# A change to a kernel

A Trainium2 kernel in Tile. Each change is traced through the code before it is run; then its result is given, and at the end why.

## The inputs

From the reference program:

~~~python
D_MODEL = 1024
BATCH = 1
SEQ = 512
DEPTH = 2
CTX_LEN = 256
GRID_W = 64
EPS = 1e-6
N_MOD = 9
D_FF = 2816
FNET_GROUPS = 4
FNET_GROUP_DIM = 128
FNET_DIM = FNET_GROUPS * FNET_GROUP_DIM
NA_HEADS = 8
NA_HEAD_DIM = 64
NA_DIM = NA_HEADS * NA_HEAD_DIM
NA_KH = 8
NA_KW = 16
AB_IN_DIM = FNET_DIM + 3 * NA_DIM
AB_OUT_DIM = FNET_DIM + NA_DIM
MLA_HEADS = 8
MLA_NOPE = 128
MLA_ROPE = 64
MLA_V = 128
MLA_Q_RANK = 384
MLA_KV_RANK = 128
MLA_IN_DIM = MLA_Q_RANK + MLA_KV_RANK + MLA_ROPE
ROPE_BASE = 10000.0
Q_BLOCK = 128
N_EVEN = (DEPTH + 1) // 2
N_ODD = DEPTH // 2
kernel_name = "hybrid_fnet_natten_mla_macaron_dit"
_drawn_inputs = setup_inputs
def setup_inputs(seed: int = 0) -> dict:
    key = jax.random.key(seed)
    ks = jax.random.split(key, 24)
    f32 = jnp.float32
    def nrm(k, shape, std):
        return jax.random.normal(k, shape, f32) * std
    return {
        "x": nrm(ks[0], (BATCH, SEQ, D_MODEL), 1.0),
        "c": nrm(ks[1], (BATCH, D_MODEL), 1.0),
        "ctx": nrm(ks[2], (BATCH, CTX_LEN, D_MODEL), 1.0),
        "c_ctx": nrm(ks[3], (D_MODEL,), 1.0),
        "ada_w": nrm(ks[4], (DEPTH, D_MODEL, N_MOD * D_MODEL), 0.5 * D_MODEL ** -0.5),
        "ada_b": nrm(ks[5], (DEPTH, N_MOD * D_MODEL), 0.02),
        "norm_g": 1.0 + nrm(ks[6], (DEPTH, 3, D_MODEL), 0.02),
        "ffn_w_gate": nrm(ks[7], (DEPTH, 2, D_MODEL, D_FF), D_MODEL ** -0.5),
        "ffn_w_up": nrm(ks[8], (DEPTH, 2, D_MODEL, D_FF), D_MODEL ** -0.5),
        "ffn_w_down": nrm(ks[9], (DEPTH, 2, D_FF, D_MODEL), D_FF ** -0.5),
        "ab_w_in": nrm(ks[10], (N_EVEN, D_MODEL, AB_IN_DIM), D_MODEL ** -0.5),
        "ab_rpb": nrm(ks[11], (N_EVEN, NA_HEADS, 2 * NA_KH - 1, 2 * NA_KW - 1), 0.1),
        "ab_w_out": nrm(ks[12], (N_EVEN, AB_OUT_DIM, D_MODEL), AB_OUT_DIM ** -0.5),
        "mla_w_in": nrm(ks[13], (N_ODD, D_MODEL, MLA_IN_DIM), D_MODEL ** -0.5),
        "mla_g_q": 1.0 + nrm(ks[14], (N_ODD, MLA_Q_RANK), 0.02),
        "mla_g_kv": 1.0 + nrm(ks[15], (N_ODD, MLA_KV_RANK), 0.02),
        "mla_w_uq": nrm(ks[16], (N_ODD, MLA_Q_RANK, MLA_HEADS * (MLA_NOPE + MLA_ROPE)), MLA_Q_RANK ** -0.5),
        "mla_w_uk": nrm(ks[17], (N_ODD, MLA_KV_RANK, MLA_HEADS * MLA_NOPE), MLA_KV_RANK ** -0.5),
        "mla_w_uv": nrm(ks[18], (N_ODD, MLA_KV_RANK, MLA_HEADS * MLA_V), MLA_KV_RANK ** -0.5),
        "mla_w_o": nrm(ks[19], (N_ODD, MLA_HEADS * MLA_V, D_MODEL), (MLA_HEADS * MLA_V) ** -0.5),
        "final_g": 1.0 + nrm(ks[20], (D_MODEL,), 0.02),
    }
def setup_inputs(seed=0):
    import zlib
    import numpy as np
    out = dict(_drawn_inputs(seed))
    spreads = {}
    factors = {'ctx': 2.76,
     'norm_g': 8.0,
     'ab_rpb': 8.0,
     'mla_g_q': 8.0,
     'mla_g_kv': 8.0,
     'final_g': 2.956}
    for name, (base, spread) in spreads.items():
        noise = np.random.default_rng([zlib.crc32(name.encode()), seed]).standard_normal(out[name].shape)
        drawn = base * np.exp(spread * noise) if base else spread * noise
        out[name] = __import__('jax').numpy.asarray(drawn.astype(out[name].dtype))
    for name, factor in factors.items():
        out[name] = (out[name] * factor).astype(out[name].dtype)
    return out
~~~

## The kernel

This version passes the check below. Parts that the changes do not touch are left out, as marked.

~~~python
from contextlib import ExitStack, contextmanager
import numpy as np
import concourse.bass as bass
import concourse.tile as tile
from concourse import mybir
from concourse.masks import make_identity
F32 = mybir.dt.float32
F32R = mybir.dt.float32r
AF = mybir.ActivationFunctionType
ALU = mybir.AluOpType
AX = mybir.AxisListType
P = 128
D = 1024
KD = D // P
SEQ = 512
CTX = 256
T = SEQ + CTX
FF = 2816
NF = FF // P
EPS = 1e-6
NEG = -1e30
LAT = (0, SEQ, 0)
CTXG = (SEQ, CTX, 1)
BOTH = (LAT, CTXG)
HALVES = ((0, 256, 0), (256, 256, 0))
NH = 260
NC = 130
def _program(tc, A, stages=None):
    nc = tc.nc
    es = ExitStack()
    PS = bass.MemoryType.PSUM
    def pool(name, bufs, stack=es, **kw):
        return stack.enter_context(tc.tile_pool(name=name, bufs=bufs, **kw))
# ... lines 34 to 40 left out
    def psum_scope(**tags):
        with ExitStack() as st:
            old = dict(psum)
            for tag, bufs in tags.items():
                psum[tag] = pool("ps_" + tag, bufs, st, space=PS)
            yield
            psum.clear()
            psum.update(old)
    def bgt():
        return psum["bg"].tile([P, 1024], F32, name="bg")
    def smt(tag="sm"):
        return psum[tag].tile([P, 512], F32, name=tag)
    ident = const.tile([P, P], F32, name="ident")
    make_identity(nc, ident)
    ones = const.tile([P, P], F32, name="ones")
    nc.vector.memset(ones, 1.0)
    eps = const.tile([P, 1], F32, name="eps")
    nc.vector.memset(eps, EPS)
    def cload(name, shape):
        t = const.tile(shape, F32, name="c_" + name)
        nc.scalar.dma_start(t, A[name])
        return t
# ... lines 63 to 68 left out
    sc = const.tile([P, KD, 2], F32, name="sc")
    nc.scalar.activation(sc, cond, AF.Silu)
    def make_sel(p):
        sel = p.tile([P, KD, 4, 32], F32R, name="sel")
        nc.vector.memset(sel.bitcast(F32), 0.0)
        for q in range(4):
            nc.scalar.copy(sel[:, :, q, 0:2], sc)
            nc.vector.tensor_tensor(sel[:, :, q, 2:4], sc, sel[:, :, q, 0:2].bitcast(F32), op=ALU.subtract)
        return sel
    onesel = const.tile([P, 2, 4, 32], F32R, name="onesel")
# ... lines 79 to 82 left out
    for k in range(KD):
        xk.append(const.tile([P, T], F32, name=f"x{k}"))
    def xload(k, g):
        sl = slice(g[0], g[0] + g[1])
        nc.sync.dma_start(xk[k][:, sl], A["xT"][k][:, sl])
    mod = [[const.tile([P, KD, 2], F32, name=f"mod{l}_{m}") for m in range(9)] for l in range(2)]
    amul = [[const.tile([P, KD, 2], F32, name=f"am{l}_{j}") for j in range(3)] for l in range(2)]
    def split(hi, lo, src, eng=None):
        nc.scalar.copy(hi, src)
        (eng or nc.vector).tensor_tensor(lo, src, hi.bitcast(F32), op=ALU.subtract)
    def wsplit(src, cols=512):
        hi = wp.tile([P, 512], F32R, name="whi")
        lo = wp.tile([P, 512], F32R, name="wlo")
        split(hi[:, :cols], lo[:, :cols], src)
        return hi, lo
    def wraw(src, ring=None):
        w = (ring or w32p).tile([P, 512], F32, name="w32")
        w = w[:, :src.shape[-1]]
        nc.sync.dma_start(w, src)
        return w
    def wload(src, ring=None):
        cols = src.shape[-1]
        out = []
        for c in range(0, cols, 512):
            n = min(512, cols - c)
            out.append(wsplit(wraw(src[:, c:c + n], ring), n))
        return out
    def wcols(w, c0, n=P):
        t, o = divmod(c0, 512)
        return [z[:, o:o + n] for z in w[t]]
    def mod_done(l, m):
        j, kind = divmod(m, 3)
        if kind == 1:
            nc.vector.scalar_tensor_tensor(amul[l][j], mod[l][m], 1.0, ng[:, 3 * l + j],
                                           op0=ALU.add, op1=ALU.mult)
        if kind == 2 and j != 1:
            nc.vector.tensor_scalar(mod[l][m], mod[l][m], 0.5, None, op0=ALU.mult)
    def mod_spread(l, m, ps, ncol, tpool, half=None):
        cols = 1024 if half is None else 512
        k0 = 4 * (half or 0)
        ks = slice(k0, k0 + cols // P)
        t = tpool.tile([P, cols], F32, name="gt", bufs=1)
# ... lines 125 to 135 left out
    def gemv_first(sel, tpool, ring):
        for m in (1, 0):
            ps = bgt()
            for k in range(KD):
                w = wload(A["ada_w"][0, k * P:(k + 1) * P, m * D:(m + 1) * D], ring=ring)
                xload(k, LAT if m == 1 else CTXG)
                st_ = sel[:, k].rearrange("p a b -> p (a b)")
                for half in range(2):
                    c = slice(half * 512, (half + 1) * 512)
                    nc.tensor.matmul(ps[:, c], st_, w[half][0], start=(k == 0), stop=False)
                    nc.tensor.matmul(ps[:, c], st_, w[half][1], start=False, stop=(k == KD - 1))
            mod_spread(0, m, ps, 4, tpool)
    def graw(src, p):
        w = p.tile([P, 512], F32, name="gw", bufs=2)
        nc.sync.dma_start(w, src)
        return w
    def gemv(l, m, acc_pool):
        for half in range(2):
            cols = slice(m * D + half * 512, m * D + (half + 1) * 512)
            acc = [acc_pool.tile([P, 512], F32, name=f"gacc{v}", bufs=1) for v in range(2)]
            for k in range(KD):
                w = graw(A["ada_w"][l, k * P:(k + 1) * P, cols], acc_pool)
                for v in range(2):
                    if k == 0:
                        nc.vector.tensor_scalar(acc[v], w, sc[:, k, v:v + 1], None, op0=ALU.mult)
                    else:
                        nc.vector.scalar_tensor_tensor(acc[v], w, sc[:, k, v:v + 1], acc[v],
                                                       op0=ALU.mult, op1=ALU.add)
                if k < KD - 1:
                    yield
            ps = smt("nr")
            for v in range(2):
                hi, lo = wsplit(acc[v])
                st_ = onesel[:, v].rearrange("p a b -> p (a b)")
                nc.tensor.matmul(ps, st_, hi, start=(v == 0), stop=False)
                nc.tensor.matmul(ps, st_, lo, start=False, stop=(v == 1))
            mod_spread(l, m, ps, 2, acc_pool, half)
            yield
    def gemv_pe(l, m, acc_pool, sel):
        for half in range(2):
            cols = slice(m * D + half * 512, m * D + (half + 1) * 512)
            ps = smt("nr")
            for k in range(KD):
                hi, lo = wsplit(graw(A["ada_w"][l, k * P:(k + 1) * P, cols], acc_pool))
                st_ = sel[:, k].rearrange("p a b -> p (a b)")
                nc.tensor.matmul(ps, st_, hi, start=(k == 0), stop=False)
                nc.tensor.matmul(ps, st_, lo, start=False, stop=(k == KD - 1))
                if k < KD - 1:
                    yield
            mod_spread(l, m, ps, 4, acc_pool, half)
            yield
    def rms_rows(srcs, n, dim, np_, adder=None, tag="sm"):
        adder = adder or nc.vector
        acc = np_.tile([P, 512], F32, name="acc", bufs=2)
        for i, s in enumerate(srcs):
            if i == 0:
                nc.scalar.activation(acc[:, :n], s, AF.Square)
            else:
                sq = np_.tile([P, 512], F32, name="sq", bufs=2)
# ... lines 195 to 200 left out
        st = tiny.tile([P, 12], F32, name="st")
# ... lines 202 to 209 left out
        dg = np_.tile([P, 512], F32, name="dg", bufs=1)
# ... lines 211 to 215 left out
    def norm(l, j, groups, hh, hl, np_):
        a = amul[l][j]
        sh = mod[l][3 * j]
        def one(t0, n, v, tag):
            with tc.high_priority(offset=400):
                pb = rms_rows([xk[k][:, t0:t0 + n] for k in range(KD)], n, D, np_, nc.gpsimd, tag)
            for k in range(KD):
                s = slice(t0, t0 + n)
                tmp = np_.tile([P, 512], F32, name="tmp", bufs=2)
                nc.vector.scalar_tensor_tensor(tmp[:, :n], xk[k][:, s], a[:, k, v:v + 1], pb[:, :n],
                                               op0=ALU.mult, op1=ALU.mult)
                hi, lo = hx(hh, k, t0, n), hx(hl, k, t0, n)
                nc.scalar.activation(hi, tmp[:, :n], AF.Identity, bias=sh[:, k, v:v + 1])
                nc.vector.scalar_tensor_tensor(lo, tmp[:, :n], sh[:, k, v:v + 1], hi.bitcast(F32),
                                               op0=ALU.add, op1=ALU.subtract)
        for i, (t0, n, v) in enumerate(groups):
            one(t0, n, v, "sm" if i else "nr")
    def mm3(out, whi, wlo, xhi, xlo, first=True, last=True, more=False):
        nc.tensor.matmul(out, whi, xhi, start=first, stop=False, skip_group_check=more)
        nc.tensor.matmul(out, whi, xlo, start=False, stop=False, skip_group_check=more)
        nc.tensor.matmul(out, wlo, xhi, start=False, stop=last, skip_group_check=more)
    def proj(outs, wts, hh, hl, groups, group_major=False):
        both = list(zip(outs, wts))
        if group_major:
            order = [(k, groups[0], b) for k in range(KD) for b in both]
            order += [(k, g, b) for g in groups[1:] for b in both for k in range(KD)]
        else:
            order = [(k, g, b) for k in range(KD) for g in groups for b in both]
        for k, (t0, n, v), (ps, w) in order:
            mm3(ps[:, t0:t0 + n], *wcols(w, k * P), hx(hh, k, t0, n), hx(hl, k, t0, n),
                k == 0, k == KD - 1)
    def down(acts, wts, gate, groups, ds=range(KD)):
        na = len(acts)
        for d in ds:
            pd = [smt() for _ in groups]
            for p, (t0, n, v) in zip(pd, groups):
                s = slice(t0, t0 + n)
                for i in range(na):
                    mm3(p[:, :n], *wcols(wts[i], d * P), acts[i][0][:, s], acts[i][1][:, s],
                        i == 0, i == na - 1)
                nc.vector.scalar_tensor_tensor(xk[d][:, s], p[:, :n], gate[:, d, v:v + 1], xk[d][:, s],
                                               op0=ALU.mult, op1=ALU.add)
    def hpool(stack):
        hp = [pool(f"hp{g}", 1, stack) for g in range(2)]
        out = []
        for z in "hl":
            out.append([[hp[g].tile([P, n], F32R, name=f"h{z}{g}{k}") for k in range(KD)]
                        for g, n in enumerate((SEQ, CTX))])
        return out
    def hx(h, k, t0, n):
        return h[0][k][:, t0:t0 + n] if t0 < SEQ else h[1][k][:, t0 - SEQ:t0 - SEQ + n]
    def wnorm(l, j, groups, nh, hp, cp, np_):
        a = amul[l][j]
        sh = mod[l][3 * j]
        B = {nm: ([hp.tile([P, nh], F32R, name=f"{nm}h{k}") for k in range(4)], [None] * 4)
             for nm in ("B11", "B21", "B22", "T1", "T2", "T3", "T4")}
        raw = {}
        def stage(name, k, kk, c0, c1, t0, v, pb, o=0):
            if (name, k) not in raw:
                raw[name, k] = (cp.tile([P, nh], F32, name="c") if name == "B21" else
                                hp.tile([P, nh], F32, name=f"r{name}{k}"))
            dst = raw[name, k][:, o:o + c1 - c0]
            nc.vector.scalar_tensor_tensor(dst, xk[kk][:, c0:c1], a[:, kk, v:v + 1], pb[:, c0 - t0:c1 - t0],
                                           op0=ALU.mult, op1=ALU.mult)
            nc.scalar.activation(dst, dst, AF.Identity, bias=sh[:, kk, v:v + 1])
        def block(name, k, src, home=None):
            tag = f"r{home}{k}" if home else f"{name}l{k}"
            B[name][1][k] = hp.tile([P, nh], F32R, name=f"{name}l{k}", tag=tag)
            split(B[name][0][k], B[name][1][k], raw[src, k])
        def sub(eng, k, dst, x, y):
            eng.tensor_tensor(raw[dst, k], raw[x, k], raw[y, k], op=ALU.subtract)
        def rms(t0, n, v, tag):
            with tc.high_priority(offset=400):
                return rms_rows([xk[k][:, t0:t0 + n] for k in range(KD)], n, D, np_, nc.gpsimd, tag)
        (t0, n, v), (t1, n1, v1) = groups
        pb = rms(t0, n, v, "nr")
        for h, nm in enumerate(("B11", "B21")):
            for k in range(4):
                stage(nm, k, 4 * h + k, 0, nh, 0, v, pb)
                block(nm, k, nm)
        if n > nh:
            for h, nm in enumerate(("B12", "B22")):
                for k in range(4):
                    stage(nm, k, 4 * h + k, nh, n, 0, v, pb)
        pb = rms(t1, n1, v1, "sm")
        for k in range(4):
            stage("B12", k, k, t1, t1 + n1, t1, v1, pb, t1 - nh)
            stage("B22", k, 4 + k, t1, t1 + n1, t1, v1, pb, t1 - nh)
            block("B22", k, "B22")
            sub(nc.vector, k, "B11", "B12", "B11")
            sub(nc.gpsimd, k, "B12", "B22", "B12")
            sub(nc.vector, k, "B22", "B22", "B11")
            block("T1", k, "B11")
        for k in range(4):
            sub(nc.gpsimd, k, "B21", "B21", "B22")
        for k in range(4):
            block("T2", k, "B22", "B11")
        for k in range(4):
            block("T3", k, "B12", "B22")
        for k in range(4):
            block("T4", k, "B21", "B12")
        return B
    def ffn(l, s, groups, parts, mods=(), first=False):
        n_all = sum(g[1] for g in groups)
        nh = n_all // 2
        np2 = NF // 2
        wi = 2 * l + s
        gate = mod[l][6 * s + 2]
        halves = (slice(0, nh), slice(nh, 2 * nh))
        with ExitStack() as st:
            if first:
                with ExitStack() as s0:
                    gemv_first(make_sel(pool("selp", 1, s0)), pool("g0", 1, s0), pool("ring", 14, s0))
            ap = pool("ap", 4, st, side="right")
            hp = pool("hp", 1, st)
            sp = pool("sp", 2, st)
            cp = pool("cp", 8, st)
            with ExitStack() as s0:
                B = wnorm(l, 2 * s, parts, nh, hp, cp, pool("np", 1, s0, side="right"))
            gs = ExitStack()
            if first:
                sel = make_sel(pool("selp", 1, gs, side="right"))
            gp = [pool("gp", 1, gs, side="right")]
            acts = {}
            def steps():
                if first:
                    yield from gemv_pe(l, 2, gp[0], sel)
                    gs.close()
                    gp[0] = pool("gp", 1, gs, side="right")
                for (l_, m_) in mods:
                    yield from gemv(l_, m_, gp[0])
            pump = steps()
            total = 2 * KD * (len(mods) + first)
            rate = total / (14.0 * (np2 - 2))
            done = [0.0]
            live = []
            def tick(n=1.0):
                if not live:
                    return
                done[0] += n * rate
                while done[0] >= 1:
                    next(pump, None)
                    done[0] -= 1
            class Mat:
                def __init__(self, kind, j, mate=None):
                    self.kind, self.j, self.mate = kind, j, mate
                    a11, a12 = self.load(0)
                    self.src = {1: a11, 2: a12, 3: a12, 6: a11}
                    self.xy = bgt()
                    self.X, self.Y = self.xy[:, 0:nh], self.xy[:, 512:512 + nh]
                    self.c, self.val, self.did = {}, {}, set()
                def load(self, i):
                    src = A["ffn_gu"][wi, self.kind, 2 * self.j + i]
                    return [wraw(src[:, t * 512:(t + 1) * 512]) for t in range(2)]
                def sums(self):
                    a21, a22 = self.load(1)
                    s1 = sp.tile([P, 512], F32, name="s")
                    nc.gpsimd.tensor_tensor(s1, a21, a22, op=ALU.add)
                    nc.gpsimd.tensor_tensor(a21, self.src[1], a21, op=ALU.subtract)
                    self.src.update({4: a22, 5: s1, 7: a21})
                def ctile(self):
                    return cp.tile([P, nh], F32, name="c")
                def product(self, p):
                    if p == 5:
                        self.sums()
                    w = [wsplit(self.src[p])]
                    if p == 5:
                        nc.gpsimd.tensor_tensor(self.src[6], self.src[5], self.src[6], op=ALU.subtract)
                    if {2, 5} <= self.did | {p} and p in (2, 5):
                        nc.gpsimd.tensor_tensor(self.src[3], self.src[3], self.src[6], op=ALU.subtract)
                    if p == 2:
                        self.Z = smt()[:, 0:nh]
                    out = {1: self.X, 5: self.Y, 2: self.Z if p == 2 else None, 6: self.X, 3: self.Y,
                           7: self.X, 4: self.X}[p]
                    hh, hl = B[{1: "B11", 2: "B21", 3: "B22", 4: "T4", 5: "T1", 6: "T2", 7: "T3"}[p]]
                    for k in range(4):
                        mm3(out, *wcols(w, k * P), hh[k], hl[k], k == 0 and p in (1, 2, 5), k == 3, p in (3, 4, 6, 7))
                    self.did.add(p)
                    if p in (1, 5, 6):
                        self.c[p] = self.ctile()
                        nc.scalar.copy(self.c[p], out)
                    if p == 2:
                        self.combine(0, 1, self.Z)
                    if p in (3, 6) and {3, 6} <= self.did:
                        self.combine(1, 6, self.Y)
                    if p == 7:
                        self.combine(3, 5, self.X)
                    if p == 4:
                        self.ready(2, self.X)
                    tick()
                def combine(self, q, p, ps):
                    nc.vector.tensor_tensor(self.c[p], ps, self.c[p], op=ALU.add)
                    self.ready(q, self.c[p])
                def ready(self, q, v):
                    if self.kind == 0:
                        g = v if q != 2 else self.ctile()
                        nc.scalar.activation(g, v, AF.Silu)
                        self.val[q] = g
                        return
                    i = 2 * self.j + q // 2
                    if i not in acts:
                        acts[i] = (ap.tile([P, T], F32R, name="ah"), ap.tile([P, T], F32R, name="al"))
                    ah, al = [t[:, halves[q % 2]] for t in acts[i]]
                    a32 = self.mate.val[q]
                    nc.vector.tensor_tensor(a32, a32, v, op=ALU.mult)
                    split(ah, al, a32)
            def dw(fs):
                out = [[] for _ in fs]
                for t in range(2):
                    for o, i in zip(out, fs):
                        o.append(wsplit(wraw(A["ffn_d"][wi, i][:, t * 512:(t + 1) * 512])))
                return out
            def D_(fs):
                down([acts[i] for i in fs], dw(fs), gate, groups)
                for i in fs:
                    del acts[i]
            g = Mat(0, 0)
            u = Mat(1, 0, g)
            for ps in ((1, 2), (5, 6, 3), (7,), (4,)):
                for m in (g, u):
                    for p in ps:
                        m.product(p)
            prev = None
            live.append(1)
            for j in range(1, np2):
                g = Mat(0, j)
                g.product(1)
                if prev:
                    prev.product(4)
                g.product(5)
                for p in (2, 6, 3, 7):
                    g.product(p)
                u = Mat(1, j, g)
                u.product(1)
                g.product(4)
                if j % 2 == 0 and j < np2 - 1:
                    D_(range(2 * j - 4, 2 * j))
                for p in (5, 2, 6, 3, 7):
                    u.product(p)
                prev = u
            for _ in pump:
                pass
            gs.close()
            fs = list(range(2 * (np2 - 3), NF))
            D_(fs[:2])
            u.product(4)
            ws = dw(fs[2:])
            for g_ in parts:
                down([acts[i] for i in fs[2:]], ws, gate, (g_,))
    def fnet():
        dq = [[dram.tile([P, T], F32, name=f"dq{c}_{i}") for i in range(2)] for c in range(4)]
        dk = [[dram.tile([P, T], F32, name=f"dk{c}_{i}") for i in range(2)] for c in range(4)]
        st = ExitStack()
        ap = pool("ap", 4, st, side="right")
        vst = ExitStack()
        a_acts = []
        with ExitStack() as s1:
            np_ = pool("np", 1, s1)
            hh, hl = hpool(s1)
            norm(0, 1, BOTH, hh, hl, np_)
            with ExitStack() as s2:
                tb = pool("tb", 1, s2)
                ft = pool("ft", 1, s2)
                qp = pool("qp", 1, s2)
                cdh = tb.tile([P, 256], F32R, name="cdh")
                cdl = tb.tile([P, 256], F32R, name="cdl")
                cnh = tb.tile([P, 4, 2, NH], F32R, name="cnh")
                cnl = tb.tile([P, 4, 2, NH], F32R, name="cnl")
                cch = tb.tile([P, 2, 2, NC], F32R, name="cch")
                ccl = tb.tile([P, 2, 2, NC], F32R, name="ccl")
                def tload(hi, lo, src):
                    cols = src.shape[-1]
                    for c in range(0, cols, 416):
                        z = slice(c, min(c + 416, cols))
                        split(hi[:, z], lo[:, z], wraw(src[:, z]), nc.gpsimd)
                def tables():
                    tload(cdh, cdl, A["t_cd"])
                    tload(cnh.rearrange("p t a b -> p (t a b)"), cnl.rearrange("p t a b -> p (t a b)"), A["t_cn"])
                    tload(cch.rearrange("p t a b -> p (t a b)"), ccl.rearrange("p t a b -> p (t a b)"), A["t_cc"])
                def project(cs, group_major=False):
                    w = [wload(A["ab_in"][c]) for c in cs]
                    p = [bgt() for _ in cs]
                    proj(p, w, hh, hl, BOTH, group_major)
                    return p
                def qk(c, which, pq=None):
                    if pq is None:
                        pq, = project([4 + 4 * which + c])
                    qh = qp.tile([P, T], F32R, name="qh")
                    ql = qp.tile([P, T], F32R, name="ql")
                    if which == 0:
                        nc.scalar.activation(qh, pq[:, :T], AF.Copy, scale=0.125)
                        nc.vector.scalar_tensor_tensor(ql, pq[:, :T], 0.125, qh.bitcast(F32),
                                                       op0=ALU.mult, op1=ALU.subtract)
                        for i, t in enumerate((qh, ql)):
                            tb_ = t.bitcast(F32)
                            nc.gpsimd.dma_start(dq[c][i][:, 0:384], tb_[:, 64:448])
                            nc.gpsimd.dma_start(dq[c][i][:, 384:448], tb_[:, 0:64])
                            nc.gpsimd.dma_start(dq[c][i][:, 448:768], tb_[:, 448:768])
                    else:
                        split(qh, ql, pq[:, :T])
                        for i, t in enumerate((qh, ql)):
                            nc.gpsimd.dma_start(dk[c][i], t.bitcast(F32))
                def fourier(pu):
                    uh = ft.tile([P, T], F32R, name="uh")
                    ul = ft.tile([P, T], F32R, name="ul")
                    split(uh, ul, pu[:, :T])
                    ah = ap.tile([P, T], F32R, name="ah")
                    al = ap.tile([P, T], F32R, name="al")
                    for (base, nt, ch, cl, m, half) in ((0, 4, cnh, cnl, NH, 260), (SEQ, 2, cch, ccl, NC, 129)):
                        abh = ft.tile([P, 1024], F32R, name="abh")
                        abl = ft.tile([P, 1024], F32R, name="abl")
                        for t2 in range(nt // 2):
                            pab = smt()
                            for i in range(2):
                                tt = 2 * t2 + i
                                ts_ = slice(base + tt * P, base + (tt + 1) * P)
                                mm3(pab[:, i * 256:(i + 1) * 256], uh[:, ts_], ul[:, ts_], cdh, cdl)
                            o = slice(t2 * 512, (t2 + 1) * 512)
                            split(abh[:, o], abl[:, o], pab)
                        pq = [smt() for _ in range(2)]
                        for z in (1, 0):
                            for tt in range(nt):
                                cs = slice(tt * 256 + z * P, tt * 256 + (z + 1) * P)
                                mm3(pq[z][:, 0:m], abh[:, cs], abl[:, cs], ch[:, tt, z, :], cl[:, tt, z, :],
                                    tt == 0, tt == nt - 1)
                        qs = np_.tile([P, 512], F32, name="tmp", bufs=2)
                        nc.scalar.copy(qs[:, :m], pq[1][:, 0:m])
                        n = nt * P
                        a32 = np_.tile([P, 512], F32, name="sq", bufs=2)
                        nc.vector.tensor_tensor(a32[:, 0:half], pq[0][:, 0:half], qs[:, 0:half], op=ALU.subtract)
                        rv = slice(259, 7, -1) if base == 0 else slice(127, 0, -1)
                        nc.vector.tensor_tensor(a32[:, half:n], pq[0][:, rv], qs[:, rv], op=ALU.add)
                        split(ah[:, base:base + n], al[:, base:base + n], a32[:, :n])
                    a_acts.append((ah, al))
                for g in range(4):
                    pq = None
                    if g == 0:
                        pu, pq = project([0, 4], True)
                        tables()
                    else:
                        pu, = project([g])
                    fourier(pu)
                    qk(g, 0, pq)
                    qk(g, 1)
            vp = pool("vp", 1, vst, side="right")
            V = vp.tile([P, 6, 8, P], F32R, name="V")
            for half in range(2):
                wv = [wload(A["ab_v"][half, kk]) for kk in range(2)]
                for tp2 in range(3):
                    pv = smt()
                    for e in range(2):
                        tt = 2 * tp2 + e
                        for k in range(KD):
                            mm3(pv[:, e * 256:(e + 1) * 256], hx(hh, k, tt * P, P), hx(hl, k, tt * P, P),
                                *wcols(wv[k // 4], (k % 4) * 256, 256), k == 0, k == KD - 1)
                    for e in range(2):
                        tt = 2 * tp2 + e
                        src = pv[:, e * 256:(e + 1) * 256].rearrange("p (h d) -> p h d", d=64)
                        hs = slice(4 * half, 4 * half + 4)
                        split(V[:, tt, hs, 0:64], V[:, tt, hs, 64:128], src)
        return st, ap, a_acts, vst, V, dq, dk
    def na(state):
        st, ap, a_acts, vst, V, dq, dk = state
        gate = mod[0][5]
        with ExitStack() as s3:
            kp = pool("kp", 3, s3)
            np2 = pool("np2", 3, s3)
            pp = pool("pp", 2, s3)
            op = pool("op", 1, s3)
            lo_h, hi_h = slice(0, 64), slice(64, 128)
            def stacks(c, e):
                hs = slice(64 * e, 64 * e + 64)
                q = kp.tile([P, T], F32R, name="qs")
                qb = q.bitcast(F32)
                nc.sync.dma_start(qb[hs], dq[c][0][hs])
                nc.sync.dma_start(qb[hi_h if e == 0 else lo_h], dq[c][1][hs])
                kt = kp.tile([P, T], F32R, name="kd")
                kb = kt.bitcast(F32)
                nc.sync.dma_start(kb[lo_h], dk[c][0][hs])
                nc.sync.dma_start(kb[hi_h], dk[c][0][hs])
                return q, kt
            def head(h, qs, qr, kd, kl, dst, o32):
                bt = np2.tile([P, 2, 256], F32, name="bt", bufs=2)
                nc.sync.dma_start(bt, A["na_bias"][h])
                pTh = pp.tile([P, 4, 512], F32R, name="pTh")
                pTl = pp.tile([P, 4, 512], F32R, name="pTl")
                kdc = kd[:, 0:SEQ].rearrange("p (c b) -> p c b", b=P)
                klc = kl[:, 0:SEQ].rearrange("p (c b) -> p c b", b=P)
                for b in range(4):
                    cs = slice(b, b + 2) if b < 3 else slice(0, 4, 3)
                    bs = slice(b * P, (b + 1) * P)
                    ps = smt("ss")
# ... lines 608 to 611 left out
                    s = np2.tile([P, 256], F32, name="s")
                    bias = bt[:, 0 if b < 3 else 1, :]
                    if b == 1:
                        nc.vector.tensor_tensor(s.rearrange("p (a b) -> p a b", b=P)[:, ::-1, :],
                                                ps[:, 0:256].rearrange("p (a b) -> p a b", b=P),
                                                bias.rearrange("p (a b) -> p a b", b=P), op=ALU.add)
                    else:
                        nc.vector.tensor_tensor(s, ps[:, 0:256], bias, op=ALU.add)
                    t = tiny.tile([P, 8], F32, name="t8")
# ... lines 621 to 623 left out
                    p = np2.tile([P, 512], F32, name="p")
# ... lines 625 to 629 left out
                    dg = np2.tile([P, P], F32, name="dg")
# ... lines 631 to 642 left out
                t = tiny.tile([P, 8], F32, name="t8")
                nc.vector.tensor_reduce(t[:, 0:2], ps.rearrange("p (b k) -> p b k", b=2), op=ALU.max, axis=AX.X,
                                        negate=True)
                p = np2.tile([P, 512], F32, name="p")
# ... lines 647 to 652 left out
                for b in range(2):
                    dg = np2.tile([P, P], F32, name="dg")
# ... lines 655 to 658 left out
                ch = pp.tile([P, 512], F32R, name="ch", bufs=1)
                cl = pp.tile([P, 512], F32R, name="cl", bufs=1)
# ... lines 661 to 664 left out
                for pt_ in (pTh, pTl):
                    ptv = pt_.rearrange("p s (a b) -> p s a b", b=P)
                    seq.append((pov[:, 0:4:3, :], V[:, 0, h, :], ptv[:, 0, 0:4:3, :]))
                    seq.append((po[:, 0:256], V[:, 1, h, :], pt_[:, 1, 0:256]))
                    seq.append((po[:, 128:384], V[:, 2, h, :], pt_[:, 0, 128:384]))
                    seq.append((po[:, 256:512], V[:, 3, h, :], pt_[:, 1, 256:512]))
                for i, (o, lh, rh) in enumerate(seq):
                    nc.tensor.matmul(o, lh, rh, start=(i == 0), stop=(i == len(seq) - 1))
                ot = op.tile([P, 512], F32, name="ot")
                nc.scalar.copy(ot[dst], po[64:128, :])
# ... lines 675 to 677 left out
                for c in range(2):
                    for i, pt_ in enumerate((ch, cl)):
                        nc.tensor.matmul(po[:, 0:256], V[:, 4 + c, h, :], pt_[:, c * 256:(c + 1) * 256],
                                         start=(c == 0 and i == 0), stop=(c == 1 and i == 1))
                ot = op.tile([P, 512], F32, name="ot")
                nc.scalar.copy(ot[dst, 0:256], po[64:128, 0:256])
                nc.vector.tensor_tensor(o32[dst, SEQ:T], po[0:64, 0:256], ot[dst, 0:256], op=ALU.add)
            def na_pair(c):
                kl = kp.tile([P, T], F32R, name="kl", bufs=2)
                o32 = op.tile([P, T], F32, name="o32")
                for e in range(2):
                    q, kt = stacks(c, e)
                    if e == 0:
                        nc.sync.dma_start(kl.bitcast(F32), dk[c][1])
                    hs = slice(64 * e, 64 * e + 64)
                    head(2 * c + e, q, hs, kt, kl, hs, o32)
                return o32
            def oact(o32):
                ah = ap.tile([P, T], F32R, name="ah")
                al = ap.tile([P, T], F32R, name="al")
                split(ah, al, o32)
                return ah, al
            def dwt(f0):
                return [wload(A["ab_out"][f0 + i]) for i in range(2)]
            o = na_pair(0)
            down(a_acts[0:2], dwt(0), gate, BOTH)
            b0 = oact(o)
            o = na_pair(1)
            down(a_acts[2:4], dwt(2), gate, BOTH)
            b1 = oact(o)
            b2 = oact(na_pair(2))
            o = na_pair(3)
            w01 = dwt(4)
            down([b0, b1], w01, gate, (LAT,))
            b3 = oact(o)
            w23 = dwt(6)
            down([b2, b3], w23, gate, (LAT,))
            down([b0, b1], w01, gate, (CTXG,))
            down([b2, b3], w23, gate, (CTXG,))
        vst.close()
        st.close()
    def mla():
        gate = mod[1][5]
        scale = 192.0 ** -0.5
        lo_h, hi_h = slice(0, 64), slice(64, 128)
        with ExitStack() as st:
            ap = pool("ap", 3, st, side="right")
            cp = pool("cp", 1, st, side="right")
            kvh = cp.tile([P, T], F32R, name="kvh")
            kvl = cp.tile([P, T], F32R, name="kvl")
            krh = cp.tile([P, T], F32R, name="krh")
            krl = cp.tile([P, T], F32R, name="krl")
            cth = cp.tile([P, 6, P], F32R, name="cth")
            ctl = cp.tile([P, 6, P], F32R, name="ctl")
            sq_ = ExitStack()
            rp_ = pool("rcp", 1, sq_, side="right")
            cqh = [rp_.tile([P, SEQ], F32R, name=f"cqh{i}") for i in range(3)]
            cql = [rp_.tile([P, SEQ], F32R, name=f"cql{i}") for i in range(3)]
            cos = rp_.tile([P, SEQ], F32, name="cos")
            sin = rp_.tile([P, SEQ], F32, name="sin")
            nc.scalar.dma_start(cos, A["t_cos"])
            nc.scalar.dma_start(sin, A["t_sin"])
            def rope(dst, src, tp):
                shf = tp.tile([P, SEQ], F32, name="shf", bufs=1)
                nc.vector.stream_shuffle(shf, src, [*range(16, 32), *range(16)])
                nc.vector.tensor_tensor(shf, shf, sin, op=ALU.mult)
                nc.vector.tensor_tensor(dst, src, cos, op=ALU.mult)
                nc.vector.tensor_tensor(dst, dst, shf, op=ALU.add)
            with ExitStack() as s1:
# ... lines 747 to 750 left out
                def zproj(cs, grps):
                    w = [wload(A["mla_in"][c]) for c in cs]
                    p = [bgt() for _ in cs]
                    proj(p, w, hh, hl, grps)
                    return p
                p = zproj([0, 1], (LAT,))
                zq = [zp.tile([P, SEQ], F32, name=f"zq{i}") for i in range(3)]
# ... lines 758 to 761 left out
                for i in range(3):
                    tmp = np_.tile([P, 512], F32, name="tmp", bufs=2)
# ... lines 764 to 766 left out
                kv32 = zp.tile([P, T], F32, name="kv32")
                nc.scalar.copy(kv32, pkv[:, :T])
                pr, = zproj([4], BOTH)
                zr = zp.tile([P, T], F32, name="zr")
# ... lines 771 to 777 left out
                kr32 = zp.tile([P, SEQ], F32, name="kr32")
# ... lines 779 to 789 left out
            with ExitStack() as s2:
                qp = pool("qp", 1, s2)
                def queries(c):
# ... lines 793 to 800 left out
                    qnh = qp.tile([P, 1024], F32R, name="qnh")
                    qnl = qp.tile([P, 1024], F32R, name="qnl")
# ... lines 803 to 808 left out
                    zr_ = qp.tile([P, SEQ], F32, name="zr_")
                    nc.scalar.copy(zr_, pr_)
                    r32 = qp.tile([P, SEQ], F32, name="r32")
                    rope(r32, zr_, qp)
                    qre = qa.tile([P, SEQ], F32R, name=f"qre{c}")
                    qro = qa.tile([P, SEQ], F32R, name=f"qro{c}")
# ... lines 815 to 818 left out
                    qph = qa.tile([P, 1024], F32R, name=f"qph{c}")
                    qpl = qa.tile([P, 1024], F32R, name=f"qpl{c}")
                    for e in range(2):
# ... lines 822 to 824 left out
                        split(qph[:, es_], qpl[:, es_], pqp)
                    qall.append((qph, qpl, qre, qro))
                for c in range(4):
                    queries(c)
            sq_.close()
            pp = pool("pp", 2, st)
            def attend(c):
                w = wraw(A["mla_ukv"][c][:, 256:512])
                uvh = up.tile([P, 256], F32R, name="uvh")
                uvl = up.tile([P, 256], F32R, name="uvl")
# ... lines 835 to 837 left out
                for e in range(2):
                    qr = hi_h if e else lo_h
                    qs = qro if e else qre
                    ah = ap.tile([P, SEQ], F32R, name="ah")
                    al = ap.tile([P, SEQ], F32R, name="al")
                    for hb in range(2):
                        pTh = pp.tile([P, 6, 256], F32R, name="pTh")
                        pTl = pp.tile([P, 6, 256], F32R, name="pTl")
                        for b2 in range(2):
# ... lines 847 to 859 left out
                            t = tiny.tile([P, 8], F32, name="t8")
                            nc.vector.tensor_reduce(t[:, 0:1], ps[:, :T], op=ALU.max, axis=AX.X)
                            nc.vector.tensor_scalar(t[:, 1:2], t[:, 0:1], -scale, None, op0=ALU.mult)
                            p = bp.tile([P, T], F32, name="p")
# ... lines 864 to 866 left out
                            dg = bp.tile([P, P], F32, name="dg")
# ... lines 868 to 879 left out
                        oh = bp.tile([P, 256], F32R, name="oh")
                        ol = bp.tile([P, 256], F32R, name="ol")
# ... lines 882 to 886 left out
                        split(ah[:, hs], al[:, hs], pv[:, 0:256])
                    out.append((ah, al))
                return out
            for c in range(4):
                acts = attend(c)
                wts = [wload(A["mla_o"][2 * c + i]) for i in range(2)]
                if c < 3:
                    down(acts, wts, gate, (LAT,))
                else:
                    for hv in HALVES:
                        down(acts, wts, gate, (hv,))
    def final():
        with ExitStack() as st:
            np_ = pool("np", 1, st)
            fp = pool("fp", 4, st)
            for (t0, n, v) in HALVES:
                sl = slice(t0, t0 + n)
                pb = rms_rows([xk[k][:, sl] for k in range(KD)], n, D, np_, nc.gpsimd, "sm" if t0 else "nr")
                for k in range(KD):
                    o = fp.tile([P, 512], F32, name="o")
                    nc.vector.scalar_tensor_tensor(o[:, :n], xk[k][:, sl], fg[:, k:k + 1], pb[:, :n],
                                                   op0=ALU.mult, op1=ALU.mult)
                    nc.sync.dma_start(A["out"][k][:, sl], o[:, :n])
    if stages and stages[0] != "f0":
        for k in range(KD):
            xload(k, LAT)
# ... lines 913 to 922 left out
    with psum_scope(**main):
        if "f0" in todo:
            ffn(0, 0, BOTH, BOTH, [(0, m) for m in range(3, 9)], first=True)
        if "m0" in todo:
            state = fnet()
# ... lines 928 to 941 left out
def _perm(a):
    return a.reshape(8, 64, -1).transpose(1, 0, 2).reshape(512, -1)
# ... lines 944 to 970 left out
def _na_bias(rpb):
# ... lines 972 to 974 left out
    for tb in range(2):
        if tb == 0:
            qc = 8 + i // 8
            kc = ki // 8
            start = qc - 8
        else:
            qc = np.where(i < 64, i // 8, 56 + (i - 64) // 8)
            kc = np.where(ki < 128, ki // 8, 48 + (ki - 128) // 8)
# ... lines 983 to 989 left out
def _colunits(w):
    r, c = w.shape
    return w.reshape(r // P, P, c // P, P).transpose(2, 1, 0, 3).reshape(c // P, P, r)
def _layout(i):
    A = {}
# ... lines 995 to 1006 left out
    A["ffn_gu"] = np.stack([np.stack([_colunits(f[n][l, s]) for n in ("ffn_w_gate", "ffn_w_up")])
                            for l in range(2) for s in range(2)])
    A["ffn_d"] = f["ffn_w_down"].reshape(4, NF, P, D)
    w = f["ab_w_in"][0]
    A["ab_in"] = _colunits(w[:, :1536])
# ... lines 1012 to 1027 left out
def kernel(**inputs):
    import concourse.bacc as bacc
    from concourse.bass_utils import run_bass_kernel_spmd
    arrays = _layout(inputs)
    nc = bacc.Bacc("TRN2", target_bir_lowering=False, num_devices=1)
    A = {n: nc.dram_tensor("in_" + n, a.shape, F32, kind="ExternalInput").ap() for n, a in arrays.items()}
    A["out"] = nc.dram_tensor("out", (KD, P, SEQ), F32, kind="ExternalOutput").ap()
    with tile.TileContext(nc) as tc:
        _program(tc, A)
    r = run_bass_kernel_spmd(nc, [{"in_" + n: a for n, a in arrays.items()}], core_ids=[0])
    o = r.results[0]["out"].reshape(D, SEQ).T.reshape(64, 8, D).transpose(1, 0, 2).reshape(1, SEQ, D)
    return np.ascontiguousarray(o)
~~~

## The check

Each version is built for the chip and then run in the instruction-level simulator with its race detector on. The run must end, and the outputs must be finite and agree with the reference within bounds. A version can fail by a data race, a semaphore race, a deadlock, NaN or inf, wrong values, a read of memory that it has not written, or a refusal by the build. The simulator fills memory that was never written with NaN and refuses most reads of bytes that still belong to an earlier tile. Tile gives a tile its slot at its first write; tiles of one tag take their slots in the order in which the code first writes them, while other ready work may be reordered; a deadlock over slots is found when the kernel is built.

## Change 1, to the kernel above

~~~diff
--- before.py
+++ after.py
@@ -403,6 +403,7 @@
                     if p == 4:
                         self.ready(2, self.X)
                     tick()
+                    dstep(2 if first and self.j == 2 else 1)
                 def combine(self, q, p, ps):
                     nc.vector.tensor_tensor(self.c[p], ps, self.c[p], op=ALU.add)
                     self.ready(q, self.c[p])
@@ -425,10 +426,21 @@
                     for o, i in zip(out, fs):
                         o.append(wsplit(wraw(A["ffn_d"][wi, i][:, t * 512:(t + 1) * 512])))
                 return out
-            def D_(fs):
-                down([acts[i] for i in fs], dw(fs), gate, groups)
+            def dsteps(fs):
+                ws = [[] for _ in fs]
+                for t in range(2):
+                    for w, i in zip(ws, fs):
+                        w.append(wsplit(wraw(A["ffn_d"][wi, i][:, t * 512:(t + 1) * 512])))
+                    for d in range(4 * t, 4 * t + 4):
+                        down([acts[i] for i in fs], ws, gate, groups, (d,))
+                        yield
                 for i in fs:
                     del acts[i]
+            queue = []
+            def dstep(n):
+                for _ in range(n):
+                    while queue and next(queue[0], 0) == 0:
+                        queue.pop(0)
             g = Mat(0, 0)
             u = Mat(1, 0, g)
             for ps in ((1, 2), (5, 6, 3), (7,), (4,)):
@@ -438,6 +450,9 @@
             prev = None
             live.append(1)
             for j in range(1, np2):
+                if j < np2 - 1 and not (first and j == 1):
+                    for i in ((0, 1) if first and j == 2 else (j - 1,)):
+                        queue.append(dsteps((2 * i, 2 * i + 1)))
                 g = Mat(0, j)
                 g.product(1)
                 if prev:
@@ -448,20 +463,20 @@
                 u = Mat(1, j, g)
                 u.product(1)
                 g.product(4)
-                if j % 2 == 0 and j < np2 - 1:
-                    D_(range(2 * j - 4, 2 * j))
                 for p in (5, 2, 6, 3, 7):
                     u.product(p)
                 prev = u
             for _ in pump:
                 pass
             gs.close()
-            fs = list(range(2 * (np2 - 3), NF))
-            D_(fs[:2])
+            fs = range(2 * (np2 - 2), NF)
+            ws = dw(fs[:2])
+            down([acts[i] for i in fs[:2]], ws[:2], gate, parts[:1], range(0, 4))
             u.product(4)
-            ws = dw(fs[2:])
-            for g_ in parts:
-                down([acts[i] for i in fs[2:]], ws, gate, (g_,))
+            down([acts[i] for i in fs[:2]], ws[:2], gate, parts[:1], range(4, 8))
+            ws += dw(fs[2:])
+            down([acts[i] for i in fs[2:]], ws[2:], gate, parts[:1])
+            down([acts[i] for i in fs], ws, gate, parts[1:])
     def fnet():
         dq = [[dram.tile([P, T], F32, name=f"dq{c}_{i}") for i in range(2)] for c in range(4)]
         dk = [[dram.tile([P, T], F32, name=f"dk{c}_{i}") for i in range(2)] for c in range(4)]
~~~

### Trace

**Step 1. Hunks in order.**
- `product` gains `dstep(2 if first and self.j == 2 else 1)` after `tick()`. It touches whatever the queue holds.
- `D_` becomes the generator `dsteps(fs)`: it loads `ffn_d` column halves through `w32`, `whi`, `wlo`, calls `down` for one `d` per step (tag `sm`, reads `acts`, reads `gate`, updates `xk[d]`), and deletes `acts` at the end. `queue` and `dstep` are new.
- The `j` loop appends pair `j-1` at its top (for `first`: nothing at `j=1`, pairs 0 and 1 at `j=2`).
- The `D_` call inside the loop goes.
- The tail covers `fs = range(18, 22)` in a new order around `u.product(4)`.

**Step 2. Generator protocol.** `while queue and next(queue[0], 0) == 0: queue.pop(0)`: a yield gives `None`, which is not 0, so the loop stops after one `down`. Exhaustion gives 0, pops, and moves to the next generator in the same call. So one unit of `n` is one `d`, and a pair takes 8 units; its `del` happens at the next unit. The first `next` already does the weight loads for `t=0` and `down` for `d=0` before its `yield`. In `t=0` each `w` has one entry, and `wcols` needs index 0 for d 0 to 3; for d 4 to 7 index 1 has been appended. Indices hold.

**Step 3. Calls per trip.** With `prev` set, one trip makes these products: g1, prev 4, g5, g2, g6, g3, g7, u1, g4, u5, u2, u6, u3, u7, which is 14. At `j=1`, `prev` is None, so it is 13. The first pair's products (j=0) run before anything is queued or `live`.

**Step 4. Slots of `ah` and `al` (pool `ap`, 4 bufs).** `acts[2j]` is first written when u's product 2 calls `combine(0, 1, self.Z)`; `acts[2j+1]` at product 7 (q=3), since `i = 2 * self.j + q // 2`. Four tiles are two pairs. In a non-first trip with `prev` set and j below 10, pair j-1 has 8 yields in calls 1 to 8 and is deleted at call 9; pair j is written from call 11, while only pair j-1 was live before that. With `first`, j=2: units are 2, then 1 (prev has `self.j == 1`), then 2 each. After 10 calls that is 2+1+16 = 19 units, more than the 16 needed for pairs 0 and 1 plus the deleting unit. So acts[4], written at call 11, comes after both deletions in code. No slot cycle here.

**Step 5. Is `gate` written when the first ffn's early steps read it?** `gate = mod[0][2]` there, produced by `gemv_pe(l, 2, ...)` through the pump. That generator yields 7 times per half, then calls `mod_spread(..., half)` and yields: half 0 on the 8th `next`, half 1 on the 16th. `total = 2*8*7 = 112`, `rate = 112/126 = 0.889`. Ticks before j=2: 13. At j=2:

- call 1 (g1), tick 14: 12 nexts; the units do d=0, 1 of pair 0
- call 2 (u1's product 4), tick 15: 13 nexts; d=2
- call 3 (g5), tick 16: 14 nexts; d=3, 4

At d=4 `down` reads `gate[:, 4, v:v+1]`. `mod_spread` takes `k0 = 4 * (half or 0)`, so k=4 to 7 belongs to half 1, whose spread is only emitted at the 16th next, about tick 18. That is two calls later. The body of `mod_spread` is partly left out, but the half-1 `ps` accumulates over all `k` and is not handed over before then. `mod` tiles come from `const`, one per name, and no other printed line writes them. The read therefore meets bytes with no earlier write in the code, so no dependency to wait on. Removing the old `D_` call matters: it ran after g4, call 9 of j=2, tick 22, 19 nexts, when both halves existed.

**Step 6. Are the activations complete when a pair is started?** For u, `if p == 4: self.ready(2, self.X)` gives q=2, so `acts[2j+1][:, halves[0]]`, columns 0 to 383 with nh=384, is written by u's product 4. That product is issued in the next trip as `prev.product(4)`, after `g.product(1)`. Pair j-1 is queued before `g.product(1)`, whose trailing `dstep` does d=0 at once.

With `first`, j=2: call 1 takes d=0, 1 of pair 0, whose product 4 ran before the loop; pair 1 starts after 8 units, by call 5, after u1's product 4 at call 2. That is in order.

With `first`, j=3: the queue is empty (step 4 shows at least 17 units done in j=2). Pair 2 is appended, `g.product(1)` runs, and `dstep(1)` performs `down([acts[4], acts[5]], ..., (0,))` over LAT columns 0:512. `acts[5]` holds only columns 384:768, from product 7; columns 0:384 of `ah` and `al` are written one call later. The same holds at j=4 to 9. In a later ffn without `first`, j=1 is safe (pair 0 whole), but j=2 reads `acts[3]` half-written.

The slot behind acts[5] was an earlier pair's, so those bytes belong to an earlier tile. Tile orders a read after writes already traced; the write comes later in the code and would only be held behind this read.

**Step 7. PSUM.** Each `down` step takes at most two `sm` tiles and evacuates them; `Z` is an `sm` tile that `combine(0, 1, self.Z)` reads before `dstep` runs. X and Y stay in their own `bg` tile. The steps are between products, so no accumulation group in Z is left open. Nothing fails here.

**Step 8. Weight rings.** A `dsteps` pair holds 4 `whi`/`wlo` tiles at most, with one more per product between steps. The old `D_` held 8 at a time. The tail holds 4, plus one in `u.product(4)`, then 8. No new peak over the printed old use.

**Step 9. Tail coverage.** j=9 queues pair 8; j=10 queues nothing, and pair 8 is finished in j=9. `fs[:2]` is 18, 19, whose product 4 ran in j=10. `parts[:1]` gets d 0 to 3, then 4 to 7; then 20, 21 after `u.product(4)`; the second part gets all four. Each (pair, group, d) appears once. The sums are complete.

**Step 10. Weighing.** Two independent reads run ahead of their writers in program order, on any schedule: `gate[:, 4]` at j=2 of the first ffn, met first, and `acts[5]` columns 0:384 at j=3. The first touches never-written memory; the second touches bytes of an earlier tile. The simulator should stop at such a read, before values can be compared. The forecast is a refused or NaN-filled read, with the read itself the primary fault.

Verdict before the run: it reads memory that it has not written, or goes out of bounds (chance of passing: 3 in 100).

### Result

The version read memory that it had not written, or went out of bounds.

~~~text
RuntimeError: Attempt to read data for sbuf tensor mod0_2_106 (id: 27) accessed memory that's uninitialized
~~~

## Trying a fix

Step 5 found this fault: `mod0_2_106` is the tile `mod[0][2]`, the first ffn's `gate`; 106 and id 27 are tool labels. Step 6 names a second early read. The repair must queue whole pairs only, after the 16th pump call, and keep the slot order of step 4.

~~~diff
--- before.py
+++ after.py
@@ -404,5 +404,5 @@
                         self.ready(2, self.X)
                     tick()
-                    dstep(2 if first and self.j == 2 else 1)
+                    dstep(3 if first and self.j == 2 else 1)
                 def combine(self, q, p, ps):
                     nc.vector.tensor_tensor(self.c[p], ps, self.c[p], op=ALU.add)
@@ -451,14 +451,16 @@
             live.append(1)
             for j in range(1, np2):
-                if j < np2 - 1 and not (first and j == 1):
-                    for i in ((0, 1) if first and j == 2 else (j - 1,)):
-                        queue.append(dsteps((2 * i, 2 * i + 1)))
                 g = Mat(0, j)
                 g.product(1)
                 if prev:
                     prev.product(4)
+                if j < np2 - 1 and not (first and j < 3):
+                    queue.append(dsteps((2 * j - 2, 2 * j - 1)))
                 g.product(5)
                 for p in (2, 6, 3, 7):
                     g.product(p)
+                if first and j == 2:
+                    for i in range(2):
+                        queue.append(dsteps((2 * i, 2 * i + 1)))
                 u = Mat(1, j, g)
                 u.product(1)
~~~

At j=2 the first `down` follows tick 21, after 17 or more pump calls, so both gate halves exist. Three units per call give 9 before `acts[4]` and 18 before `acts[5]`. Later pairs start after `prev.product(4)` and finish 8 units before `acts[2j]` is written. The remaining risk is the left-out buffer counts of the weight rings, with more tiles interleaved, and a slot cycle there; that looks modest. Chance of passing: 85 in 100.

The patched version passed the check.

The patched version passed the simulator's check and was not run on a chip. The patch cures the first read, and by the code the one step 6 names; neither hunk was tested alone. It gives up the overlap of `down` with the first seven products of the first ffn's j=2, puts up to three units behind each later one until both pairs are done, and starts the other pairs two products later (one at j=1, where `prev` is None). Pacing the pump faster in j=1 is another place to mend the gate read, but it would leave the read of step 6.

## Why change 1 failed

The rule comes from code order: a read traced before its write has no writer to wait for. Before the change, `D_` ran after `g.product(4)` of j=2, behind both spreads of the gate and behind `prev.product(4)`.

A chip would be harmed: `down` would scale by whatever those bytes held. Columns 0 to 3 would likely be taken before the 0.5 factor of `mod_done`, but its call is left out (not run).

The trace in hindsight. The forecast before the first run was right. Step 5 decided it, and its counts (14 nexts at the early read, 16 needed for half 1, 19 where the old `D_` ran) recount correctly. One clause in it is false: "no other printed line writes them". The printed `mod_done` rewrites `mod[l][m]` in place by 0.5 for m=2; it likely needs the spread first, so the finding stands.

Step 6 named a second fault, real by the code, though the run stopped earlier and never showed it alone. The patched version lacks it, since it appends `dsteps((2 * j - 2, 2 * j - 1))` after `prev.product(4)`.

Step 5 used the partly omitted `mod_spread`; the message fits its reading.

To carry over. When a consumer is moved earlier in a kernel that fills its operand through a rate-paced generator, count the generator steps done at the consumer's first trip, separately for each part of the operand, and check that the last producing step precedes it in code order.
